# A change to a kernel

A Trainium2 kernel in Tile. Each change is traced through the code before it is run; then its result is given, and at the end why.

## The inputs

From the reference program:

~~~python
D_MODEL = 1024
BATCH = 1
SEQ = 256
DEPTH = 2
CHUNK = 64
EPS = 1e-6
GMLP_BLOCK = 128
A_HEADS = 4
A_WIDTH = D_MODEL // 2
A_HEAD_DIM = A_WIDTH // A_HEADS
POOL_WINDOWS = (2, 4, 8, 16)
B_GROUPS = len(POOL_WINDOWS)
B_WIDTH = D_MODEL // 2
B_GROUP_DIM = B_WIDTH // B_GROUPS
AB_IN_WIDTH = 2 * A_WIDTH + B_WIDTH
AB_OUT_WIDTH = A_WIDTH + B_WIDTH
RWKV_HEAD_DIM = 64
RWKV_HEADS = D_MODEL // RWKV_HEAD_DIM
DECAY_RANK = max(32, round(1.8 * D_MODEL ** 0.5 / 32) * 32)
AAA_RANK = max(32, round(1.8 * D_MODEL ** 0.5 / 32) * 32)
MV_RANK = max(32, round(1.3 * D_MODEL ** 0.5 / 32) * 32)
GATE_RANK = max(32, round(0.6 * D_MODEL ** 0.8 / 32) * 32)
GN_EPS = 64e-5
FFN_HIDDEN = ((8 * D_MODEL // 3 + 255) // 256) * 256
N_EVEN = (DEPTH + 1) // 2
N_ODD = DEPTH // 2
DEPTH_2 = 1
CONV_DIM = 1024
CONV_KERNEL = 31
N_HEADS = 8
QK_NOPE_DIM = 128
QK_ROPE_DIM = 64
V_HEAD_DIM = 128
Q_LORA_RANK = 384
KV_LORA_RANK = 256
ROPE_THETA = 10000.0
Q_BLOCK = 128
N_BRANCHES = 2
def setup_inputs(seed=0):
    out = dict(first_inputs(seed))
    for name, value in second_inputs(seed + 1).items():
        if name != "x":
            out[name + "_2"] = value
    return out
def setup_inputs(seed=0):
    import zlib
    import numpy as np
    out = dict(_drawn_inputs(seed))
    spreads = {}
    factors = {'ffn_norm': 2.889,
     'final_norm': 2.98,
     'sgu_gain': 6.13,
     'rwkv_w1': 8.0,
     'rwkv_w2': 8.0,
     'rwkv_a0': 3.2,
     'rwkv_a1': 3.386,
     'rwkv_a2': 3.439,
     'rwkv_k_k': 3.658,
     'rwkv_ln_w': 3.125,
     'rwkv_ln_b': 6.662,
     'b_ada_2': 3.875,
     'g_pre_mix_2': 7.677,
     'g_post_mix_2': 28.172,
     'g_pre_mlp_2': 24.687,
     'g_post_mlp_2': 30.048,
     'conv_b_2': 64.0,
     'conv_norm_g_2': 44.976,
     'conv_norm_b_2': 200.0,
     'q_norm_g_2': 8.0,
     'kv_norm_g_2': 8.0}
    for name, (base, spread) in spreads.items():
        noise = np.random.default_rng([zlib.crc32(name.encode()), seed]).standard_normal(out[name].shape)
        drawn = base * np.exp(spread * noise) if base else spread * noise
        out[name] = __import__('jax').numpy.asarray(drawn.astype(out[name].dtype))
    for name, factor in factors.items():
        out[name] = (out[name] * factor).astype(out[name].dtype)
    return out
~~~

## The kernel

This version passes the check below. Parts that the changes do not touch are left out, as marked.

~~~python
import math
from contextlib import ExitStack
import numpy as np
import concourse.bass as bass
import concourse.tile as tile
from concourse import mybir
F32 = mybir.dt.float32
F32R = mybir.dt.float32r
BF16 = mybir.dt.bfloat16
I32 = mybir.dt.int32
U32 = mybir.dt.uint32
AF = mybir.ActivationFunctionType
ALU = mybir.AluOpType
AX = mybir.AxisListType
P = 128
T = 256
D = 1024
KD = 8
NF = 22
NM = 32
CHT = 8
# ... lines 22 to 45 left out
    ("conv_w", 248),
]
_o = 0
for _n, _c in _PVL:
    PV[_n] = _o
    _o += _c
# ... lines 52 to 58 stand in the diff
for _n, _c in _CL:
    CST[_n] = _o
    _o += _c
NCST = _o
def consts():
    c = np.zeros((P, NCST), np.float32)
    def put(n, a):
        c[:, CST[n]:CST[n] + a.shape[1]] = a
    p = np.arange(P)
    put("ident", np.eye(P, dtype=np.float32))
    put("ones", np.ones((P, P), np.float32))
    put("bones", (p[:, None] // 64 == p[None, :] // 64).astype(np.float32))
    put("onec", np.full((P, 1), 1.0, np.float32))
# ... lines 72 to 81 stand in the diff
    r = np.ones((P, 256), np.float32)
    r[:, ::64] = 0.0
    put("reset", r)
    pm = np.zeros((P, P), np.float32)
    for m in range(P):
        if m % 64 < 32:
# ... lines 88 to 90 left out
    put("perm", pm)
    put("cmask", np.where(p[:, None] >= p[None, :], 0.0, -1e30).astype(np.float32))
    return c
def pool_counts():
    t = np.arange(16)
    return np.concatenate(
        [np.float32(w) / np.minimum(t + 1, w).astype(np.float32) for w in (2, 4, 8, 16)]
    ).astype(np.float32)[None, :]
def w_block(inputs, src):
    if isinstance(src[0], tuple):
        return np.hstack([w_block(inputs, part)[:, 0:64] for part in src])
    name, layer, r0, nr, rpad, segs = src
    w = inputs[name]
    w = w[layer]
    out = np.zeros((P, P), np.float32)
    o = 0
    for c0, n in segs:
        for q in (rpad if isinstance(rpad, tuple) else (rpad,)) if c0 is not None else ():
# ... lines 109 to 113 left out
class Weights:
# ... lines 115 to 131 left out
    def load_to(self, c):
        while self.nload <= min(c, NCH - 1):
            for _ in self.load():
                pass
    def split(self, parts=1):
# ... lines 137 to 142 left out
        hi = self.hp.tile([P, CHT * P], F32R, tag="hi", name="hi")
        lo = self.hp.tile([P, CHT * P], F32R, tag="lo", name="lo")
# ... lines 145 to 148 left out
        for i in range(parts):
            s = slice(i * n, (i + 1) * n)
            self.nc.scalar.activation(out=hi[:, s], in_=raw[:, s], func=AF.Copy)
            eng.tensor_tensor(out=lo[:, s], in0=raw[:, s], in1=hi[:, s].bitcast(F32), op=ALU.subtract)
            yield
        self.hl[c] = (hi, lo)
        self.nsplit += 1
    def split_to(self, pos):
        last = min(pos, NTILES - 1) // CHT
        while self.nsplit <= last:
            self.load_to(self.nsplit + self.ahead)
            for _ in self.split():
# ... lines 161 to 175 left out
    def take(self, srcs):
# ... lines 177 to 181 left out
        hi, lo = self.hl[q]
# ... lines 183 to 193 left out
        t = self.k.mp.tile([P, 512], F32, tag="sq" if self.parts else "acc", name="sq", bufs=2)
# ... lines 195 to 209 left out
class Kern:
    def __init__(self, ctx, tc, io, stop=None, dbg=None):
# ... lines 212 to 214 left out
        self.cp = self.pool("cst", 1)
        self.rawp = self.pool("raw", 4)
        self.hlp = self.pool("hl", 4)
        self.xp = self.pool("x", 1)
        self.mp = self.pool("mid", 3)
        self.tp = self.pool("tiny", 3)
        self.ps = self.pool("ps", 8, space=bass.MemoryType.PSUM)
        self.sp = None
        self.ws = Weights(self.nc, io["w"], self.rawp, self.hlp)
# ... lines 224 to 228 left out
    def pool(self, name, bufs, ctx=None, **k):
        return (ctx or self.ctx).enter_context(self.tc.tile_pool(name=name, bufs=bufs, **k))
    def phase(self, bufs, mids):
# ... lines 232 to 234 left out
        self.sp = self.pool(f"phase{self.nph}", bufs, ctx, reuse_waits="tile")
        return ctx
    def after(self, n, fn):
        self.later.append([n, fn])
# ... lines 239 to 257 left out
    def slot(self, name, shape=(P, KD, T), dt=F32):
        return self.sp.tile(list(shape), dt, tag="s", name=name)
    def mid(self, name, shape=(P, 512), dt=F32):
        return self.sp.tile(list(shape), dt, tag="m", name=name, bufs=self.nmid)
    def tiny(self, name, shape, dt=F32, tag="t", bufs=None):
        return self.tp.tile(list(shape), dt, tag=tag, name=name, bufs=bufs)
    def bank(self, name="ps", shape=(P, 512), dt=F32):
        return self.ps.tile(list(shape), dt, tag="ps", name=name)
    def pv(self, n, j=0, w=1):
        return self.pvt[:, PV[n] + j:PV[n] + j + w]
    def cst(self, n, w):
        return self.cstt[:, CST[n]:CST[n] + w]
    def tt(self, out, a, b, op):
        self.nc.vector.tensor_tensor(out=out, in0=a, in1=b, op=op)
    def stt(self, out, a, s, b, op0, op1, **k):
        self.nc.vector.scalar_tensor_tensor(out=out, in0=a, scalar=s, in1=b, op0=op0, op1=op1, **k)
    def ts(self, out, a, s1, s2, op0, op1=None):
        if op1 is None:
            self.nc.vector.tensor_scalar(out=out, in0=a, scalar1=s1, scalar2=None, op0=op0)
        else:
            self.nc.vector.tensor_scalar(out=out, in0=a, scalar1=s1, scalar2=s2, op0=op0, op1=op1)
    def act(self, out, a, f, **k):
        self.nc.scalar.activation(out=out, in_=a, func=f, **k)
    def mm(self, out, lhsT, rhs, start=True, stop=True):
# ... lines 282 to 289 stand in the diff
        self.act(self.tiny("wa", [P, 1], tag="n2m"), z[:, 0:1], AF.Copy)
# ... lines 291 to 298 stand in the diff
    def dump(self, name, ap):
        if name in self.dbg:
            self.nc.sync.dma_start(out=self.dbg[name], in_=ap)
    def mm3(self, out, w, x, first, last):
        (wh, wl), (xh, xl) = w, x
        self.mm(out, wh, xh, first, False)
        self.mm(out, wh, xl, False, False)
        self.mm(out, wl, xh, False, last)
    def gemm(self, X, ks, banks, epi, kouter=2):
        i = 0
        if kouter:
            grp = banks[:kouter]
            pss = [self.bank() for _ in grp]
            for ki, k in enumerate(ks):
                for b, ps in zip(grp, pss):
                    for j, src in enumerate(b):
                        w = self.ws.take([src(k)])
                        self.mm3(ps[:, j * T:(j + 1) * T], w, X(k), ki == 0 and j == 0, ki == len(ks) - 1)
            for ps in pss:
                epi(i, ps)
                i += 1
        for b in banks[kouter:]:
            ps = self.bank()
            for j, src in enumerate(b):
                for ki, k in enumerate(ks):
                    w = self.ws.take([src(k)])
                    self.mm3(ps[:, j * T:(j + 1) * T], w, X(k), ki == 0 and j == 0, ki == len(ks) - 1)
            epi(i, ps)
            i += 1
    def mm3_tok(self, pss, w, x, first, last, halves=(0, 1)):
        (wh, wl), (xh, xl) = w, x
        for tt in halves:
            s = slice(tt * P, (tt + 1) * P)
            self.mm(pss[tt], xh[:, s], wh, first, False)
            self.mm(pss[tt], xh[:, s], wl, False, False)
            self.mm(pss[tt], xl[:, s], wh, False, last)
    def gemm_tok(self, X, ks, srcs, epi):
        pss = [self.bank() for _ in range(2)]
        for ki, k in enumerate(ks):
            self.mm3_tok(pss, self.ws.take(srcs(k)), X(k), ki == 0, ki == len(ks) - 1)
        for tt in range(2):
            epi(tt, pss[tt])
    def rsqrt(self, m, shape, tag, idle=False, rows=slice(0, P)):
        n = 2
        t = self.tiny("rs_t", shape, tag=tag + "t", bufs=n)[rows]
        y = self.tiny("rs_y", shape, tag=tag + "y", bufs=n + 1)[rows]
        p = self.tp.tile(list(shape[:1]) + [16], F32, tag="rsp", name="rs_p", bufs=4)[rows, 0:shape[1]]
        self.ts(t.bitcast(U32), m.bitcast(U32), 1, None, ALU.logical_shift_right)
        self.ts(y.bitcast(I32), t.bitcast(I32), -1.0, RS_MAGIC, ALU.mult, ALU.add)
        if self.ws.share or idle:
# ... lines 349 to 353 left out
            self.ts(p, t, 0.375, -1.25, ALU.mult, ALU.add)
# ... lines 355 to 369 left out
    def table(self, f, last):
        self.act(self.tiny("wa", [P, 1], tag="n2m"), last, f, scale=0.0)
    def rsqrt_act(self, m, shape, tag):
        s = self.tiny("rs_t", shape, tag=tag + "t", bufs=2)
        y = self.tiny("rs_y", shape, tag=tag + "y", bufs=3)
        self.act(s, m, AF.Sqrt)
        self.nc.vector.reciprocal(out=y, in_=s)
# ... lines 377 to 381 left out
        ps = self.bank("sums")
# ... lines 383 to 388 left out
    def rstd(self, ps, width, eps, idle=False):
# ... lines 390 to 396 left out
        for tt in range(2):
# ... lines 398 to 402 left out
        ps = self.bank("bcps")
# ... lines 404 to 409 left out
    def split(self, hi, lo, x, scale=None):
# ... lines 411 to 413 left out
        self.act(hi, x, AF.Identity, scale=col)
        self.stt(lo, x, col, hi.bitcast(F32), ALU.mult, ALU.subtract)
    def rb(self, bc, n=2):
# ... lines 417 to 439 left out
    def main_x(self, n=T):
        return (self.xp.tile([P, KD, n], F32R, tag="xh", name="xh"),
                self.xp.tile([P, KD, n], F32R, tag="xl", name="xl"))
# ... lines 443 to 448 left out
    def gemm_fold(self, xs, srcs):
        pss = [self.bank("fold") for _ in srcs]
# ... lines 451 to 455 left out
    def ffn(self, layer, xs, sums, nxt):
        xh, xl = xs
# ... lines 458 to 491 left out
    def mixer(self, xs, sums, nxt):
        nc = self.nc
        xh, xl = xs
        X = lambda k: (xh[:, k, :], xl[:, k, :])
# ... lines 496 to 530 left out
        ss = self.tiny("ss", [P, 2], tag="vss")
# ... lines 532 to 535 left out
        psb, psv = [self.bank() for _ in range(2)], [self.bank() for _ in range(2)]
# ... lines 537 to 589 left out
        self.gemm(X, range(KD), [[lambda k, m=m: win(k, m) for m in (2 * j, 2 * j + 1)] for j in range(2)], epi_u, kouter=0)
# ... lines 591 to 601 left out
    def rwkv(self, sums, nxt):
# ... lines 603 to 607 left out
        pair = lambda name: sp.tile([P, 4112], F32, tag="pair", name=name, bufs=2)
# ... lines 609 to 644 left out
        di = lambda ms: eg[ms.start // 4][:, 2048:3072].rearrange("p (a t) -> p a t", a=4)[:, ms.start % 4:ms.start % 4 + 2, :]
        ddg = [e[:, 3072:4112].rearrange("p (m c t) -> p m c t", m=4, c=4) for e in eg]
        dd = lambda ms: ddg[ms.start // 4][:, ms.start % 4:ms.start % 4 + 2]
        two = lambda j: slice(2 * j, 2 * j + 2)
        X2 = self.sp.tile([P, 2, T], F32R, tag="gs", name="X2", bufs=1)
        def low_rank():
            z = self.mid("z", (P, 2, T))
            self.tt(z, psw.rearrange("p (x t) -> p x t", x=2), self.rb(bcs), ALU.mult)
            self.tt(z[:, 0, 1:T], z[:, 0, 1:T], z[:, 1, 0:T - 1], ALU.add)
            up = slice(64, 128)
            self.act(z[up, 1, :], z[0:64, 0, :], AF.Tanh)
            for i in range(2):
                v = z[up, 1 - i, :]
                hi = self.sp.tile([P, T], F32R, tag="tb", name="tb", bufs=2)
                self.act(hi[up, :], v, AF.Copy)
                self.act(X2[0:64, i, :], v, AF.Copy)
                self.tt(X2[up, i, :], v, hi[up, :].bitcast(F32), ALU.subtract)
        def decay_rate(i, j):
# ... lines 663 to 671 left out
            if i == 0:
                o = flat(S(two(j)))
                self.ts(o, o, 1.0, None, ALU.add)
        def run_sums(j):
            for m in range(2):
                o = S(two(j))[:, m, :]
                nc.vector.tensor_tensor_scan(out=o, data0=self.cst("reset", 256), data1=o,
                                             initial=0.0, op0=ALU.mult, op1=ALU.add)
        hb = self.tiny("hb", [P, 3, KD], tag="hb", bufs=1)
        w0h, a0h = hb[:, 0, :], hb[:, 1, :]
        self.ts(hb[:, 0:2, :].rearrange("p a k -> p (a k)"), self.pv("w0", 0, 16), 0.5, None, ALU.mult)
        ka, ika = hb[:, 2, :], self.tiny("ika", [P, KD], tag="ika")
        self.ts(ka, self.pv("k_a", 0, 8), 0.5, None, ALU.mult)
        self.ts(ika, self.pv("k_a", 0, 8), -0.5, 1.0, ALU.mult, ALU.add)
        xr = self.main_x()
        xk = self.slot("xk")
        psr = [self.bank("r") for _ in range(4)]
        ws.share = 0.0
        for k in range(KD):
            hn_tile(k)
            t = self.mid("xm", (P, T))
# ... lines 693 to 710 left out
        BK = [self.slot("BK", (P, 4, 4, 2, 64)) for _ in range(2)]
        AR = [self.slot("AR", (P, 4, 4, 2, 64)) for _ in range(2)]
        rk = self.slot("rk")
        c4 = lambda ap: ap.rearrange("p a (c t) -> p a c t", c=4)
        arv = lambda X, j, x: X[j // 2][:, 2 * j % 4:2 * j % 4 + 2, :, x, :]
        dC = self.tiny("dC", [P, KD, 4], tag="dC")
        def decays(j):
            ms = two(j)
            nc.vector.memset(dd(ms)[:, :, :, 0:1], 1.0)
            self.act(dd(ms)[:, :, :, 1:65], c4(S(ms)), AF.Exp, scale=-0.5 * DEC)
            self.act(flat(di(ms)), flat(S(ms)), AF.Exp, scale=0.5 * DEC)
            self.tt(arv(AR, j, 1), psr[j].rearrange("p (a c t) -> p a c t", a=2, c=4), dd(ms)[:, :, :, 1:65], ALU.mult)
            for m in range(2):
                self.act(rk[:, 2 * j + m, :], half(psr[j], m), AF.Copy, scale=self.pv("r_k", 2 * j + m))
# ... lines 725 to 731 stand in the diff
            for m in range(2):
                self.act(kku[:, m, :], half(ps, m), AF.Copy, scale=self.pv("k_k", 2 * j + m))
            for m in range(2):
                self.act(u[:, m, :], av(ms)[:, m, :], AF.Identity, scale=ka[:, 2 * j + m:2 * j + m + 1],
                         bias=ika[:, 2 * j + m:2 * j + m + 1])
            sq = self.mid("sqk", (P, 2, T))
            self.act(flat(sq), flat(kku), AF.Square)
            self.stt(arv(AR, j, 0), c4(kku), -1.0, dd(ms)[:, :, :, 0:64], ALU.mult, ALU.mult)
            t, kp = self.mid("t", (P, 2, T)), self.mid("kp", (P, 2, T))
            self.stt(t, av(ms), 1.0, kku, ALU.add, ALU.mult)
            self.tt(arv(BK, j, 0), c4(t), c4(di(ms)), ALU.mult)
            self.tt(flat(kp), ps, flat(u), ALU.mult)
            self.tt(arv(BK, j, 1), c4(kp), c4(di(ms)), ALU.mult)
# ... lines 745 to 765 stand in the diff
        def key_half(g, between):
            pss = [self.bank("k") for _ in range(2)]
            for kk in range(4):
                w = ws.take_whole([full("rwkv_w_k", 0, k, m * P) for k in (2 * kk, 2 * kk + 1) for m in range(4 * g, 4 * g + 4)])
                for i, k in enumerate((2 * kk, 2 * kk + 1)):
                    for m in range(4):
                        self.mm(half(pss[m // 2], m), w[4 * i + m], xk[:, k, :], k == 0 and m % 2 == 0, k == KD - 1)
                between(kk)
            psk[2 * g], psk[2 * g + 1] = pss
        def between0(kk):
            decays(kk)
# ... lines 777 to 783 stand in the diff
            for i in range(4):
                for par in range(2):
                    q = slice(64 * par, 64 * par + 64)
# ... lines 787 to 793 stand in the diff
        def by_tokens(g, cs):
            for c in cs:
                ps = self.bank("bkt")
                for i in range(4):
# ... lines 798 to 814 stand in the diff
            ps = self.bank("cf")
# ... lines 816 to 825 stand in the diff
                            cf[:, tt, 8:16].unsqueeze(2).to_broadcast([P, 8, 64]), ALU.mult)
                    continue
# ... lines 828 to 839 stand in the diff
            n, w = 31 - s, s + 1
            t = sp.tile([P, T], F32, tag="tb", name="tb", bufs=2)
            tv = t[:, 0:n * w].rearrange("p (a b) -> p a b", a=n)
            h = [(0, n)] if n * w < 100 else [(0, n // 2), (n // 2, n)]
            for a, b in h:
                self.tt(tv[:, a:b, :], Ab[:, s + 1 + a:s + 1 + b, s:s + 1].to_broadcast([P, b - a, w]),
                        Xb[:, s:s + 1, 0:w].to_broadcast([P, b - a, w]), ALU.mult)
            for a, b in h:
                o = Xb[:, s + 1 + a:s + 1 + b, 0:w]
# ... lines 849 to 862 left out
        psv = [[None, None] for _ in range(2)]
        def values(n):
            for tt in range(2):
                psv[tt][n] = self.bank("v")
            for k in range(KD):
# ... lines 868 to 870 left out
                for tt in range(2):
                    self.mm(psv[tt][n], xv[:, k, tt * P:(tt + 1) * P], wt[:, 512 * (k % 2):512 * (k % 2) + 512], k == 0, k == KD - 1)
# ... lines 873 to 885 left out
        ABX = self.slot("ABX", (P, 2, 32, 32))
        Ab, Xb = ABX[:, 0], ABX[:, 1]
        nc.gpsimd.memset(Xb, 0.0)
        v0, v1, ga = values(0), values(1), gates()
        next(v0)
        for j in (2, 3):
            sqs[j] = keys(j)
        next(v0)
        by_problems(0)
        next(v0)
        scores(0, 1)
# ... lines 897 to 911 stand in the diff
            psg = next(ga)
        gm = self.mid("gm")
        gmt = gm[:, 0:448].rearrange("p (t c) -> p t c", t=2)
        self.act(gmt[:, :, 0:P], psg[:, 0:320].rearrange("p (t c) -> p t c", t=2)[:, :, 0:P], AF.Tanh, scale=0.5)
        for tt in range(2):
            self.act(gmt[:, tt, P:224].rearrange("p (a b) -> p a b", a=3),
                     psg[:, tt * 160 + P:tt * 160 + 160].unsqueeze(1).to_broadcast([P, 3, 32]), AF.Tanh, scale=0.5)
        self.table(AF.Sqrt, gmt[:, 1, 223:224])
        gh = sp.tile([P, 512], F32R, tag="gs", name="gh", bufs=1)
        gl = self.mp.tile([P, T], F32R, tag="bc", name="gl", bufs=2)
        def gate_turn():
            ps = self.bank("gt")
            for tt in range(2):
                self.tr(ps[:, tt * P:(tt + 1) * P], gmt[:, tt, 0:P], P)
                self.tr(ps[0:96, T + tt * P:T + (tt + 1) * P], gmt[:, tt, P:224], P)
            z = self.mid("gz")
            for q, o in ((slice(0, P), slice(0, T)), (slice(0, 96), slice(T, 2 * T))):
                self.ts(z[q, o], ps[q, o], 0.5, 0.5, ALU.mult, ALU.add)
                self.act(gh[q, o], z[q, o], AF.Copy)
            self.tt(gl, z[:, 0:T], gh[:, 0:T].bitcast(F32), ALU.subtract)
            q, o = slice(32, 64), slice(T, 2 * T)
            self.tt(gh[q, o], z[q, o], gh[q, o].bitcast(F32), ALU.subtract)
        for g in range(2):
            for cs in ((0, 1), (2, 3)):
                next(v0)
# ... lines 937 to 1004 stand in the diff
            heads = lambda ap: ap.rearrange("p (a b) -> p a b", b=64)
            va = self.tiny("va", [P, 16], tag="gv", bufs=2)
            for gs in ((0, 1),) if tt == 0 else ((0,), (1,)):
                o = slice(8 * gs[0], 8 * gs[-1] + 8)
                for g in gs:
                    nc.vector.tensor_reduce(out=va[:, 8 * g:8 * g + 8], in_=heads(sq[g]), axis=AX.X, op=ALU.add)
                self.ts(va[:, o], va[:, o], 1.0 / 64, GN_EPS, ALU.mult, ALU.add)
                rs = self.rsqrt_act(va[:, o], [P, 8 * len(gs)], f"g{8 * len(gs)}")
                for g in gs:
                    yv = heads(yn[tt][:, g * 512:(g + 1) * 512])
                    r = rs[:, 8 * (g - gs[0]):8 * (g - gs[0]) + 8]
                    eng[g].tensor_tensor(out=yv, in0=yv, in1=r.unsqueeze(2).to_broadcast([P, 8, 64]), op=ALU.mult)
        def turn(tt, j):
            ts = slice(tt * P, (tt + 1) * P)
            ps = self.bank("yt")
            for i in range(2):
                m = 2 * j + i
                self.tr(ps[:, i * P:(i + 1) * P], yn[tt][:, m * P:(m + 1) * P], P)
            t = self.mid("yt", (P, 2, P)) if tt == 0 else None
            for i in range(2):
                o, iv, g = rk[:, 2 * j + i, ts], ps[:, i * P:(i + 1) * P], self.pv("ln_w", 2 * j + i)
                if tt == 0:
                    self.act(t[:, i, :], iv, AF.Copy, scale=g)
                else:
                    self.stt(o, iv, g, o, ALU.mult, ALU.add)
            if tt == 0:
                o = rk[:, 2 * j:2 * j + 2, ts]
                nc.gpsimd.tensor_tensor(out=o, in0=o, in1=t, op=ALU.add)
        W = self.xp.tile([P, 16, 64], F32, tag="xh", name="W")
# ... lines 1034 to 1040 stand in the diff
                self.mm(ps[rows(par), vcol(i)], AR[g][rows(par), i, c, x, :], old[rows(par), 4 * g + i, :],
# ... lines 1042 to 1051 stand in the diff
                ov, iv = o[0:64, 8 * g + par:8 * g + 8:2, :], ps[rows(par), 0:256].rearrange("p (a b) -> p a b", a=4)
                if par == 0:
                    nc.vector.tensor_copy(out=ov, in_=iv)
                else:
                    self.act(ov, iv, AF.Copy)
        Wn = removals(0)
        for c in range(4):
            uv = UV[c // 2][:, c % 2, :]
            uvh = uv.rearrange("p (a b) -> p a b", a=16)
            old, st = sts[:, (c + 1) % 2], sts[:, c % 2]
            Wp = Wn
            with self.tc.high_priority():
                for g in range(2):
                    if c:
                        by_state(g, c, 0, Wp[g], old, False)
                    copy_out(W, g, Wp[g])
# ... lines 1068 to 1074 stand in the diff
                    for i, par in ips:
                        self.mm(ps[rows(par), vcol(i)], BK[g][:, i, c, par, :], uv[:, vcol(8 * g + 2 * i + par)])
                    gs4 = slice(4 * g, 4 * g + 4)
                    o, iv = st[:, gs4, :], ps[:, 0:256].rearrange("p (a b) -> p a b", a=4)
                    dcb = dC[:, gs4, c:c + 1].to_broadcast([P, 4, 64])
                    if c:
                        self.tt(o, iv, old[:, gs4, :], ALU.add)
# ... lines 1082 to 1087 stand in the diff
            yh = yn[c // 2].rearrange("p (a b) -> p a b", a=16)
            for g in range(2):
                ps = self.bank("Y")
# ... lines 1091 to 1097 stand in the diff
                    sq = [self.mid("gsq") for _ in range(2)]
                for par in range(2):
                    ov = yh[y0:y0 + 64, 8 * g + par:8 * g + 8:2, :]
                    iv = ps[rows(par), 0:256].rearrange("p (a b) -> p a b", a=4)
                    if par == 0:
                        nc.vector.tensor_copy(out=ov, in_=iv)
# ... lines 1104 to 1110 stand in the diff
                for j in range(4):
                    turn(0, j)
        w0 = ws.take([("rwkv_g2", 0, 0, P, 0, ((m * P, P),)) for m in range(KD)])
        w1 = ws.take([("rwkv_g2", 0, P, 32, (0, 32, 64), ((m * P, P),)) for m in range(KD)])
        nc.gpsimd.tensor_copy(out=w1[0][64:96, :], in_=w1[1][64:96, :])
        gf = [self.bank("g2") for _ in range(4)]
        def gated(j):
            turn(1, j)
            for ms in ((slice(0, 1), slice(1, 2)) if j == 0 else (slice(2 * j, 2 * j + 2),)):
                o = flat(rk[:, ms, :])
                self.tt(o, o, gf[j][:, (ms.start - 2 * j) * T:(ms.stop - 2 * j) * T], ALU.mult)
                self.split(flat(yx[0][:, ms, :]), flat(yx[1][:, ms, :]), o)
        for m in range(KD):
            c = slice(m * P, (m + 1) * P)
# ... lines 1125 to 1130 stand in the diff
        nx = nxt()
        ws.share = 0.0
        self.gemm(XX(yx), range(KD), pairs("rwkv_w_o"), self.residual_epi(*nx))
        return nx
    def ada_setup(self):
        nc = self.nc
        self.cb = self.ap.tile([P, D], F32, tag="cb", name="cb", bufs=1)
        nc.sync.dma_start(out=self.cb, in_=self.io["c"].partition_broadcast(P))
        self.act(self.cb, self.cb, AF.Silu)
        if not hasattr(self, "mod"):
            self.mod = self.cp.tile([P, 48], F32, tag="mod", name="mod")
        def step(j):
            t = self.ap.tile([P, D], F32, tag="ada", name="ada", bufs=2)
# ... lines 1144 to 1146 left out
    def ada_done(self):
        self.tt(self.mod, self.mod, self.pv("b_ada", 0, 48), ALU.add)
        m = self.mod
        gs = self.cp.tile([P, 32], F32, tag="gs", name="gs")
# ... lines 1151 to 1157 left out
    def modulate(self, k, xs, scol, bc, shift):
        t = self.mid("mod", (P, T,), F32)
        xh, xl = xs[0][:, k, 0:T], xs[1][:, k, 0:T]
        self.stt(t, self.h[:, k, :], scol, bc, ALU.mult, ALU.mult)
        self.act(xh, t, AF.Identity, bias=shift[:, k:k + 1])
        self.stt(xl, t, shift[:, k:k + 1], xh.bitcast(F32), ALU.add, ALU.subtract)
    def rope_tables(self):
        nc = self.nc
        pi = self.cst("reset", T).bitcast(I32)
        ang = self.mid("ang", (P, T,), F32)
        nc.vector.tensor_copy(out=ang, in_=pi)
        self.ts(ang, ang, self.cst("invf", 1), None, ALU.mult)
        rope = self.slot("rope", (P, 2, T))
# ... lines 1171 to 1173 left out
        for j, ph in ((0, 0.25), (1, 0.0)):
            k = self.mid("k", (P, T,), F32)
            r = rope[:, j, :]
            self.ts(k, ang, 1.0 / (2.0 * math.pi), ph, ALU.mult, ALU.add)
            self.ts(k, k, MAGIC, MAGIC, ALU.add, ALU.subtract)
# ... lines 1179 to 1182 left out
            if j == 0:
                self.ts(r, r, math.pi / 2, None, ALU.add)
            self.ts(r, r, 3.141592, -3.141592, ALU.min, ALU.max)
# ... lines 1186 to 1188 left out
    def mixer2(self, xs, sums, nxt):
# ... lines 1190 to 1195 left out
        cmask = self.slot("cmask", (P, 2, P), BF16)
        nc.vector.tensor_copy(out=cmask[:, 0, :], in_=self.cst("cmask", 128))
        nc.vector.tensor_copy(out=cmask[:, 1, :], in_=self.cst("ident", 128))
        lat = {}
        def stats():
            ps1, ps2 = sums[0].done(), sums[1].done()
            m = self.tiny("m14", [P, 4], tag="n4m")
            self.ts(m[:, 2:4], ps1[:, 0:2], 1.0 / D, EPS, ALU.mult, ALU.add)
            self.ts(m[:, 0:2], ps2[:, 0:2], 1.0 / D, None, ALU.mult)
# ... lines 1205 to 1216 left out
        X = lambda k: (xs[0][:, k, 0:T], xs[1][:, k, 0:T])
        NFOLD = 3
        pss = self.gemm_fold(xs, [lambda k, m=m, j=j: win(k, j * 1024 + m * P) for m in range(NFOLD) for j in range(2)])
# ... lines 1220 to 1264 left out
        for i, ps in enumerate(pss):
# ... lines 1266 to 1275 left out
        self.gemm(X, range(KD), [[lambda k, c=c: win(k, c) for c in (2048, 2176)],
                                 [lambda k, c=c: win(k, c) for c in (2304, 2432)],
                                 [lambda k: win(k, 2560), kr_src]], epi_lat, kouter=2)
# ... lines 1279 to 1303 left out
        self.gemm(X, range(KD), [[lambda k, m=m: win(k, m * P), lambda k, m=m: win(k, 1024 + m * P)] for m in range(NFOLD, 8)],
                  epi_glu, kouter=0)
# ... lines 1306 to 1308 left out
        def copied(dst, scale=1.0):
            return lambda j, ps: self.act(dst[:, 2 * j:2 * j + 2, :], v2(ps), AF.Copy, scale=scale)
# ... lines 1311 to 1422 left out
        ch, cl = self.new_x("c")
# ... lines 1424 to 1439 left out
        def ln4():
            rb = self.bcast(ln["r"])
            for j in range(4):
                ms = slice(2 * j, 2 * j + 2)
# ... lines 1444 to 1459 left out
        def epi_m(j, ps):
            t = self.mid("ya", (P, 2, T,), F32)
            ms = slice(2 * j, 2 * j + 2)
# ... lines 1463 to 1469 left out
    def post(self, X, ks, banks, gcol, xs, xcol, sums):
        pss = {}
# ... lines 1472 to 1498 left out
    def mlp(self, xs, sums):
# ... lines 1500 to 1503 left out
        src = lambda m: (lambda k: full("w_mlp_in_2", 0, k, m * P))
# ... lines 1505 to 1510 left out
        NFOLD = 6
        pss = self.gemm_fold(xs, [src(m) for m in range(NFOLD)])
# ... lines 1513 to 1517 left out
        for m, ps in enumerate(pss):
# ... lines 1519 to 1537 left out
        for tt in range(2):
# ... lines 1539 to 1543 left out
        ss = self.tiny("fs", [P, 2, 3], tag="fs")
# ... lines 1545 to 1566 left out
        pss = [self.bank() for _ in range(3)]
# ... lines 1568 to 1594 left out
        self.cstt = self.cp.tile([P, NCST], F32, tag="cst", name="cstt")
# ... lines 1596 to 1600 left out
        for _ in self.ws.load(2):
# ... lines 1602 to 1689 left out
def layout(inputs, order):
    i = {k: np.asarray(v) for k, v in inputs.items()}
    pv = np.zeros((P, NPV), np.float32)
    def put(n, v):
        c = _cols(v)
        pv[:, PV[n]:PV[n] + c.shape[1]] = c
# ... lines 1696 to 1714 left out
    for n, src in enumerate(order):
# ... lines 1716 to 1749 left out
~~~

## The check

Each version is built for the chip and then run in the instruction-level simulator with its race detector on. The run must end, and the outputs must be finite and agree with the reference within bounds. A version can fail by a data race, a semaphore race, a deadlock, NaN or inf, wrong values, a read of memory that it has not written, or a refusal by the build. The simulator fills memory that was never written with NaN and refuses most reads of bytes that still belong to an earlier tile. Tile gives a tile its slot at its first write; tiles of one tag take their slots in the order in which the code first writes them, while other ready work may be reordered; a deadlock over slots is found when the kernel is built.

## Change 1, to the kernel above

~~~diff
--- before.py
+++ after.py
@@ -52,7 +52,7 @@
 NPV = _o
 CST = {}
 _CL = [
-    ("ident", 128), ("ones", 128), ("onec", 1), ("bones", 128), ("invf", 1), ("hind", 128),
+    ("ident", 128), ("ones", 128), ("onec", 1), ("bones", 128), ("invf", 1), ("hwin", 64),
     ("tri", 128), ("reset", 256), ("perm", 128), ("cmask", 128),
 ]
 _o = 0
@@ -72,10 +72,9 @@
     ex = (np.arange(0, 64, 2, dtype=np.float32) / np.float32(64)).astype(np.float32)
     invf = (np.float32(1.0) / np.power(np.float32(10000.0), ex).astype(np.float32)).astype(np.float32)
     put("invf", invf[p % 32][:, None])
-    hi = np.zeros((P, 8, 16), np.float32)
-    for m in range(8):
-        hi[p, m, 2 * m + p // 64] = 1.0
-    put("hind", hi.reshape(P, 128))
+    hi = np.zeros((P, 64), np.float32)
+    hi[p, 32 + p // 64] = 1.0
+    put("hwin", hi)
     s = (p % 64)[:, None]
     t = (p % 64)[None, :]
     put("tri", np.where(p[None, :] < 64, s < t, s <= t).astype(np.float32))
@@ -282,8 +281,6 @@
         self.nc.tensor.matmul(out=out, lhsT=lhsT, rhs=rhs, start=start, stop=stop, skip_group_check=True)
     def tr(self, out, a, n, p0=0):
         self.nc.tensor.transpose(out, a, self.cst("ident", 128)[p0:p0 + n, p0:p0 + n])
-    def turn(self, out, a, rows):
-        self.mm(out, a, self.cst("ident", 128)[rows, rows])
     def warm(self):
         z = self.mp.tile([P, T], F32, tag="dg", name="warm", bufs=1).bitcast(BF16)
         self.nc.gpsimd.memset(z, 0.0)
@@ -291,8 +288,8 @@
         ps = self.bank("warm")
         for _ in range(10):
             self.mm(ps, z[:, 0:P], z)
-    def busy(self, n):
-        o = self.cst("ones", 128).bitcast(BF16)
+    def busy(self, n, src=None):
+        o = (self.cst("ones", 128) if src is None else src[:, 0:P]).bitcast(BF16)
         ps = self.bank("busy")
         for _ in range(n):
             self.mm(ps[:, 0:T], o[:, 0:P], o)
@@ -725,7 +722,7 @@
             nc.vector.tensor_copy(out=dC[:, ms, :], in_=dd(ms)[:, :, :, 64])
         psk = {}
         kps = {}
-        ssps = []
+        pdps = []
         def keys(j):
             ms, ps = two(j), psk[j]
             u, kku = self.mid("u", (P, 2, T)), self.mid("kku", (P, 2, T))
@@ -745,21 +742,17 @@
             kps[j] = kp
             return sq
         def squares(j, sq):
-            if not ssps:
-                ssps.append(self.bank("ssps"))
+            if not pdps:
+                pdps.append(self.bank("pd"))
             for m in range(2):
                 mm = 2 * j + m
-                self.mm(ssps[0][0:16, 0:T], self.cst("hind", 128)[:, mm * 16:(mm + 1) * 16], sq[:, m, :], mm == 0, mm == 7)
+                for b in range(2):
+                    q = 64 * (mm // 4) + 32 * b
+                    for c in range(4):
+                        o = 8 * c + 2 * (mm % 4)
+                        self.mm(pdps[0][q:q + 32, 0:32], self.cst("hwin", 64)[:, 32 - o:64 - o],
+                                sq[:, m, 64 * c + 32 * b:64 * c + 32 * b + 32], mm % 4 == 0 and c == 0, mm % 4 == 3 and c == 3)
         pd = self.tiny("pd", [P, 32], tag="pd")
-        def norms():
-            ss = self.mid("ss16", (16, T))
-            self.ts(ss, ssps[0][0:16, 0:T], 1e-24, 2.0, ALU.max, ALU.mult)
-            for b in range(2):
-                for g in range(2):
-                    for c in range(4):
-                        p0 = 64 * g + 32 * b + 8 * c
-                        nc.sync.dma_start(out=pd[p0:p0 + 8, :],
-                                          in_=ss[8 * g:8 * g + 8, c * 64 + b * 32:c * 64 + b * 32 + 32])
         def rkk(j):
             o = flat(rk[:, two(j), :])
             self.tt(o, o, flat(kps.pop(j)), ALU.mult)
@@ -777,7 +770,7 @@
             for k in (2 * kk, 2 * kk + 1):
                 mix(3, k, xv[:, k, :])
         xv, xg = [self.xp.tile([P, KD, T], F32, tag=t, name=n) for t, n in (("xh", "xv"), ("xl", "xg"))]
-        SC = [pair("SC")[:, 0:4096].rearrange("p (i x t) -> p i x t", i=32, x=2) for _ in range(2)]
+        SC = [pair("SC")[:, 0:4096].rearrange("p (x t i) -> p x t i", i=32, x=2) for _ in range(2)]
         tri = self.cst("tri", 128)
         def scores(c, g):
             pss = [self.bank("sce"), self.bank("sco")]
@@ -787,7 +780,7 @@
                     self.mm(pss[par][:, i * P:(i + 1) * P], BK[g][q, i, c, :, :].rearrange("p a t -> p (a t)"),
                             AR[g][q, i, c, :, :].rearrange("p a t -> p (a t)"))
             for par in range(2):
-                o = SC[g][:, 8 * c + par:8 * c + 8:2, :, :].rearrange("p a x t -> p a (x t)")
+                o = SC[g][:, :, :, 8 * c + par:8 * c + 8:2].rearrange("p x t a -> p a (x t)")
                 iv = pss[par].rearrange("p (a t) -> p a t", a=4)
                 msk = tri.unsqueeze(1).to_broadcast([P, 4, P])
                 self.tt(o, iv, msk, ALU.mult)
@@ -798,17 +791,21 @@
                     self.tr(ps[:, i * P:(i + 1) * P], BK[g][:, i, c, :, :].rearrange("p a t -> p (a t)"), P)
                 self.act(BK[g][:, :, c, :, :], ps.rearrange("p (i a t) -> p i a t", i=4, a=2), AF.Copy)
         def by_problems(g):
-            for e in range(2):
-                ps = self.bank("rb")
-                for i in range(16):
-                    for b in range(2):
-                        q = slice(32 * b, 32 * b + 32)
-                        self.turn(ps[q, i * 32:(i + 1) * 32], SC[g][q, :, 0, 32 * b + 16 * e + i], q)
-                o = Ab[64 * g:64 * g + 64, 16 * e:16 * e + 16, :].rearrange("p a b -> p (a b)")
-                if e == 0 and g == 1:
-                    nc.vector.tensor_copy(out=o, in_=ps[0:64, :])
-                else:
-                    self.act(o, ps[0:64, :], AF.Copy)
+            ps = self.bank("rb")
+            for b in range(2):
+                for e in range(8):
+                    o = 32 * b + 4 * e
+                    self.mm(ps[:, b * T + 32 * e:b * T + 32 * e + 32],
+                            SC[g][:, 0, o:o + 4, :].rearrange("p t h -> p (t h)"), self.cst("ident", 128)[:, 32 * b:32 * b + 32])
+            for q in range(4):
+                for b in range(2):
+                    p0 = 64 * g + 32 * b
+                    o = Ab[p0:p0 + 32, q:32:4, :]
+                    iv = ps[32 * q:32 * q + 32, b * T:b * T + T].rearrange("p (a s) -> p a s", a=8)
+                    if g == 1 and q % 2:
+                        nc.vector.tensor_copy(out=o, in_=iv)
+                    else:
+                        self.act(o, iv, AF.Copy)
         ip = self.tiny("ip", [P, 32], tag="pd")
         cf = self.tiny("cf", [P, 2, 16], tag="cf", bufs=3)
         def coefs():
@@ -816,10 +813,11 @@
             for tt in range(2):
                 for m in range(KD):
                     self.mm(ps[:, 16 * tt + 2 * m:16 * tt + 2 * m + 2], rk[:, m, tt * P:(tt + 1) * P],
-                            self.cst("hind", 128)[:, 0:2])
+                            self.cst("hwin", 64)[:, 32:34])
             self.act(cf.rearrange("p a b -> p (a b)"), ps[:, 0:32], AF.Copy)
+        bos = {}
         def bonus(n):
-            bo = self.hlp.tile([P, 2, 512], F32, tag=("hi", "lo")[n], name="bo")
+            bo = bos[n] = self.hlp.tile([P, 2, 512], F32, tag=("hi", "lo")[n], name="bo")
             for tt in range(2):
                 if n:
                     self.tt(bo[:, tt, :].rearrange("p (a b) -> p a b", a=8), psv[tt][n].rearrange("p (a b) -> p a b", a=8),
@@ -828,12 +826,13 @@
                 for hh in range(8):
                     q = slice(64 * hh, 64 * hh + 64)
                     self.act(bo[:, tt, q], psv[tt][n][:, q], AF.Copy, scale=cf[:, tt, hh:hh + 1])
+        def bonus_turn(n):
             for j in (2 * n, 2 * n + 1):
                 ps = self.bank("bon")
                 for m in (2 * j, 2 * j + 1):
                     for tt in range(2):
                         o = (m % 2) * T + tt * P
-                        self.tr(ps[:, o:o + P], bo[:, tt, (m % 4) * P:(m % 4 + 1) * P], P)
+                        self.tr(ps[:, o:o + P], bos[n][:, tt, (m % 4) * P:(m % 4 + 1) * P], P)
                 for m in (2 * j, 2 * j + 1):
                     self.act(rk[:, m, :], half(ps, m), AF.Identity, bias=self.pv("ln_b", m))
         def solve(s):
@@ -897,15 +896,19 @@
         for j in (2, 3):
             squares(j, sqs[j])
         scores(1, 1)
-        norms()
+        self.ts(pd, pdps[0][:, 0:32], 1e-24, 2.0, ALU.max, ALU.mult)
+        nc.vector.reciprocal(out=ip, in_=pd)
+        nc.vector.tensor_copy(out=Xb.rearrange("p a b -> p (a b)")[:, 0:1024:33], in_=ip)
         scores(2, 1)
         scores(3, 1)
         for j in (2, 3):
             rkk(j)
-        nc.vector.reciprocal(out=ip, in_=pd)
-        nc.vector.tensor_copy(out=Xb.rearrange("p a b -> p (a b)")[:, 0:1024:33], in_=ip)
+        def divided(g):
+            q = slice(64 * g, 64 * g + 64)
+            self.tt(Ab[q], Ab[q], ip[q].unsqueeze(2).to_broadcast([64, 32, 32]), ALU.mult)
+        divided(0)
         by_problems(1)
-        self.tt(Ab, Ab, ip.unsqueeze(2).to_broadcast([P, 32, 32]), ALU.mult)
+        divided(1)
         for s in range(31):
             solve(s)
         for _ in range(4):
@@ -937,68 +940,93 @@
                 by_tokens(g, cs)
         next(v0)
         coefs()
-        for i in range(8):
-            next(v1)
-            if i == 3:
-                bonus(0)
         self.dump("Xb", ABX)
         UV = [self.slot("UV", (P, 2, 1024)) for _ in range(2)]
         for u in UV:
             nc.gpsimd.memset(u[0:64, :, :], 0.0)
-        def copied(o, iv, g):
-            if g == 0:
+        ms, mv = self.tiny("ms", [P, 2, 16], tag="cf", bufs=3), self.tiny("mv", [P, 4, 16], tag="mv", bufs=1)
+        def means(n):
+            for tt in range(2):
+                nc.vector.tensor_reduce(out=ms[:, tt, 8 * n:8 * n + 8], in_=psv[tt][n].rearrange("p (a b) -> p a b", a=8),
+                                        axis=AX.X, op=ALU.add)
+        def upper(n):
+            for c in range(4):
+                o, iv = UV[c // 2][64:128, c % 2, n * 512:(n + 1) * 512], psv[c // 2][n][64 * (c % 2):64 * (c % 2) + 64, :]
+                self.act(o, iv, AF.Copy)
+        def copied(o, iv, e):
+            if e % 2 == 0:
                 nc.vector.tensor_copy(out=o, in_=iv)
             else:
                 self.act(o, iv, AF.Copy)
-        X1 = self.xp.tile([64, 2, 32, 32], F32, tag="xl", name="X1")
-        for e in range(4):
+        X1 = self.xp.tile([P, 2, 32, 32], F32, tag="xl", name="X1")
+        nc.gpsimd.memset(X1, 0.0)
+        block = lambda b: self.cst("ident", 128).rearrange("p (g b h) -> p b g h", g=2, b=2)[:, b]
+        by_col = lambda ps, q: ps[32 * q:32 * q + 32, :].rearrange("p (e a) -> p a e", e=8)
+        def first_block():
+            ps = self.bank("x1")
+            for e in range(8):
+                for q in range(4):
+                    self.mm(ps[32 * q:32 * q + 32, 64 * e:64 * e + 64], Xb[:, :, 4 * e + q], block(0))
+            for q in range(4):
+                copied(X1[0:32, :, :, q:32:4].rearrange("p g h e -> p (g h) e"), by_col(ps, q), q)
+        def blocks(b):
             ps = self.bank("xt")
-            for i in range(8):
+            for e in range(8):
+                self.mm(ps[:, 64 * e:64 * e + 64], Xb[:, 4 * e:4 * e + 4, :].rearrange("p t s -> p (t s)"), block(b))
+            return ps
+        def blocks_out(b, ps):
+            for q in range(4):
                 for g in range(2):
-                    self.turn(ps[32 * g:32 * g + 32, i * 64:(i + 1) * 64], Xb[64 * g:64 * g + 64, 8 * e + i, :], slice(64 * g, 64 * g + 64))
-            for b in range(2):
-                for g in range(2):
-                    copied(SC[g][32 * b:32 * b + 32, :, 0, 32 * b + 8 * e:32 * b + 8 * e + 8],
-                           ps[32 * g:32 * g + 32, :].rearrange("p (i b c) -> p b c i", i=8, b=2)[:, b], g)
-            if e % 2 == 0:
-                ps1 = self.bank("x1")
-            for i in range(8):
-                for g in range(2):
-                    o = (8 * (e % 2) + i) * 32
-                    self.turn(ps1[32 * g:32 * g + 32, o:o + 32], Xb[64 * g:64 * g + 32, :, 8 * e + i], slice(64 * g, 64 * g + 32))
-            if e % 2:
-                for g in range(2):
-                    copied(X1[0:32, g, :, 8 * e - 8:8 * e + 8], ps1[32 * g:32 * g + 32, :].rearrange("p (i c) -> p c i", i=16), g)
-        for e in range(2):
+                    copied(SC[g][32 * b:32 * b + 32, 0, 32 * b + q:32 * b + 32:4, :],
+                           ps[32 * q:32 * q + 32, :].rearrange("p (e g h) -> p g e h", e=8, g=2)[:, g], g)
+        Q = {}
+        rows = lambda par: slice(64 * par, 64 * par + 64)
+        def below(cp):
+            ps = self.bank("q")
+            for i in range(16):
+                for par in range(2):
+                    g, ch = i // 8, 16 * cp + 2 * (i % 8) + par
+                    self.mm(ps[64 * par + 32:64 * par + 64, 32 * i:32 * i + 32], SC[g][:, 0, 32:64, ch], X1[:, g, ch, :])
+            for par in range(2):
+                copied(Q[0][32:64, :, 16 * cp + par:16 * cp + 16:2, :],
+                       ps[64 * par + 32:64 * par + 64, :].rearrange("p (g a t) -> p g a t", g=2, a=8), par)
+        def corner(cp):
+            ps = self.bank("x21")
+            for i in range(16):
+                for par in range(2):
+                    g, ch = i // 8, 16 * cp + 2 * (i % 8) + par
+                    self.mm(ps[64 * par:64 * par + 32, 32 * i:32 * i + 32], Q[0][:, g, ch, :], SC[g][:, 0, 32:64, ch])
             for g in range(2):
-                ps = self.bank("q")
-                for i in range(16):
-                    ch = 16 * e + i
-                    self.mm(ps[32:64, i * 32:(i + 1) * 32], SC[g][0:32, ch, 0, 32:64], X1[0:32, g, ch, :])
-                copied(X1[32:64, g, 16 * e:16 * e + 16, :].rearrange("p a b -> p (a b)"), ps[32:64, :], g)
-        ms, mv = self.tiny("ms", [P, 2, 16], tag="cf", bufs=3), self.tiny("mv", [P, 4, 16], tag="mv", bufs=1)
-        for tt in range(2):
-            for n in range(2):
-                nc.vector.tensor_reduce(out=ms[:, tt, 8 * n:8 * n + 8], in_=psv[tt][n].rearrange("p (a b) -> p a b", a=8),
-                                        axis=AX.X, op=ALU.add)
+                for par in range(2):
+                    copied(SC[g][0:32, 0, 32:64, 16 * cp + par:16 * cp + 16:2].rearrange("p t a -> p a t"),
+                           ps[64 * par:64 * par + 32, T * g:T * g + T].rearrange("p (a t) -> p a t", a=8), par)
+        for i in range(4):
+            next(v1)
+            if i == 1:
+                bonus(0)
+                upper(0)
+                means(0)
+        first_block()
+        xt = [blocks(b) for b in (1, 0)]
+        Q[0] = self.slot("Q", (P, 2, 32, 32))
+        nc.gpsimd.memset(Q[0], 0.0)
+        blocks_out(1, xt[0])
+        next(v1)
+        next(v1)
+        below(0)
+        next(v1)
+        below(1)
+        next(v1)
+        blocks_out(0, xt[1])
+        corner(0)
+        means(1)
         for c in range(4):
             self.act(mv[64:128, c, :], ms[64 * (c % 2):64 * (c % 2) + 64, c // 2, :], AF.Copy, scale=-1.0 / 64)
-        for c in range(4):
-            for n in range(2):
-                o, iv = UV[c // 2][64:128, c % 2, n * 512:(n + 1) * 512], psv[c // 2][n][64 * (c % 2):64 * (c % 2) + 64, :]
-                self.act(o, iv, AF.Copy)
-        for e in range(2):
-            for g in range(2):
-                ps = self.bank("x21")
-                for i in range(16):
-                    ch = 16 * e + i
-                    self.mm(ps[0:32, i * 32:(i + 1) * 32], X1[32:64, g, ch, :], SC[g][32:64, ch, 0, 32:64])
-                copied(SC[g][0:32, 16 * e:16 * e + 16, 0, 32:64], ps[0:32, :].rearrange("p (a b) -> p a b", a=16), g)
+        upper(1)
         for c in range(4):
             o = UV[c // 2][64:128, c % 2, :].rearrange("p (a b) -> p a b", a=16)
             nc.gpsimd.tensor_tensor(out=o, in0=o, in1=mv[64:128, c, :].unsqueeze(2).to_broadcast([64, 16, 64]), op=ALU.add)
         bonus(1)
-        gate_turn()
         yn = [self.hlp.tile([P, 1024], F32, tag=t, name="yn") for t in ("hi", "lo")]
         yx = self.new_x("yx")
         def gn(tt, sq, eng):
@@ -1034,7 +1062,6 @@
         sts = self.xp.tile([P, 2, KD, 64], F32, tag="xl", name="st")
         nc.gpsimd.memset(W[64:128, :, :], 0.0)
         vcol = lambda hh: slice(hh * 64, (hh + 1) * 64)
-        rows = lambda par: slice(64 * par, 64 * par + 64)
         ips = [(i, par) for i in range(4) for par in range(2)]
         def by_state(g, c, x, ps, old, first):
             for i, par in ips:
@@ -1042,10 +1069,11 @@
                         first and i == 0, False)
         def removals(c):
             pss = [self.bank("W") for _ in range(2)]
+            q = slice(64, P) if c == 0 else slice(0, P)
             for g in range(2):
                 for i, par in ips:
-                    self.mm(pss[g][rows(par), vcol(i)], SC[g][:, 8 * c + 2 * i + par, 0, :],
-                            UV[c // 2][:, c % 2, vcol(8 * g + 2 * i + par)], i == 0, c == 0)
+                    self.mm(pss[g][rows(par), vcol(i)], SC[g][q, 0, :, 8 * c + 2 * i + par],
+                            UV[c // 2][q, c % 2, vcol(8 * g + 2 * i + par)], i == 0, c == 0)
             return pss
         def copy_out(o, g, ps):
             for par in range(2):
@@ -1068,7 +1096,7 @@
                 for g in range(2):
                     ps = self.bank("U")
                     for i, par in ips:
-                        self.mm(ps[rows(par), vcol(i)], SC[g][:, 8 * c + 2 * i + par, 0, :], W[:, 8 * g + 2 * i + par, :])
+                        self.mm(ps[rows(par), vcol(i)], SC[g][:, 0, :, 8 * c + 2 * i + par], W[:, 8 * g + 2 * i + par, :])
                     copy_out(uvh, g, ps)
                 for g in range(2) if c < 3 else ():
                     ps = self.bank("S")
@@ -1082,6 +1110,8 @@
                         self.tt(o, o, dcb, ALU.mult)
                     else:
                         self.tt(o, iv, dcb, ALU.mult)
+            if c == 0:
+                corner(1)
             if c < 3:
                 Wn = removals(c + 1)
             y0 = 64 * (c % 2)
@@ -1091,7 +1121,7 @@
                 if c:
                     by_state(g, c, 1, ps, old, True)
                 for i, par in ips:
-                    self.mm(ps[rows(par), vcol(i)], SC[g][:, 8 * c + 2 * i + par, 1, :], uv[:, vcol(8 * g + 2 * i + par)],
+                    self.mm(ps[rows(par), vcol(i)], SC[g][:, 1, :, 8 * c + 2 * i + par], uv[:, vcol(8 * g + 2 * i + par)],
                             c == 0 and i == 0, True)
                 o = yn[c // 2][y0:y0 + 64, g * 512:(g + 1) * 512]
                 if c % 2 == 0 and g == 0:
@@ -1104,7 +1134,11 @@
                     else:
                         self.act(ov, iv, AF.Copy)
                 self.act(sq[g][y0:y0 + 64], o, AF.Square)
+            if c == 0:
+                bonus_turn(0)
+                bonus_turn(1)
             if c == 1:
+                gate_turn()
                 gn(0, sq, (nc.gpsimd, nc.gpsimd))
             elif c == 3:
                 gn(1, sq, (nc.vector, nc.gpsimd))
@@ -1125,6 +1159,7 @@
             self.mm3(half(gf[m // 2], m), (w0[0][:, c], w0[1][:, c]), (gh[:, 0:T], gl), m % 2 == 0, False)
             self.mm(half(gf[m // 2], m), w1[0][0:96, c], gh[0:96, T:2 * T], False, True)
             if m == 6:
+                self.busy(10, sq[1])
                 gated(0)
         for j in range(1, 4):
             gated(j)
~~~

### Trace

1. Hunks in order.
   - The constant `hind` (128 columns) becomes `hwin` (64).
   - The method `turn` goes, and `busy` gains `src`.
   - `squares` accumulates straight into a bank "pd", and `norms` with its DMAs goes.
   - `SC` becomes `[P, x=2, t=64, i=32]`, with `scores` and `by_problems` following it.
   - `coefs` uses `hwin`. `bonus` is cut into `bonus` and `bonus_turn`.
   - The `ip` scaling becomes `divided(g)`.
   - The `X1`, block and corner code is rewritten with a new slot `Q`. The value copies are spread out.
   - `removals(0)` reads rows 64:128. `corner(1)`, `bonus_turn` and `gate_turn` move into the chunk loop. `busy(10, sq[1])` is added.

2. Does the window stay in 64 columns? `o = 8 * c + 2 * (mm % 4)` runs from 0 (columns 32:64) to 30 (columns 2:34). The ones at 32 and 33 land on window columns o and o+1. For mm=5, c=2, b=1: q=96, o=18, so rows 114 and 115 result. The removed DMA put `ss` rows 10 and 11 at p0=64+32+16=112, offsets 2 and 3, also 114 and 115. Columns 64c+32b agree.

3. Do the start flags clear each other? Each (g,b) owns one quadrant. `mm % 4 == 0 and c == 0` is its first matmul, and the 15 others accumulate. The Trainium skill's PSUM page gives the zero region as the bank times the quadrants written, so four groups in one bank are independent. All use K=128, so one row tile writes the bank. Position 96 is a legal column tile.

4. `norms` removed: its DMA wrote `pd`. Now `self.ts(pd, pdps[0][:, 0:32], ...)` writes all 128x32 before `reciprocal` reads it. `Xb`'s diagonal comes after its Pool memset, and Tile orders the overlap. `divided(0)` needs `Ab[0:64]` from `by_problems(0)` and `ip`; both precede it. `divided(1)` follows `by_problems(1)`.

5. `scores`: the x stride is 2048 = 64*32, so `(x t)` merges with stride 32. Output, `iv` and `msk` are all [128,4,128]. Over c and par all 32 channels are written in every row.

6. `by_problems`: out row is 32*t+h, and the column 256b+32e+s holds SC[32b+s, 0, 32b+4e+t, h]. The copy for q sends it to Ab[64g+32b+h, 4e+q, s]. For e=7, q=3 that is t=31. The removed code had the same map. K=128 now reads every row against the identity, and step 5 covers those writes, so the added products are zero times finite.

7. `first_block`: the output is Xb[64g+h, t, 4e+q] at row 32q+t, column 64e+32g+h. `by_col` gives [32,64,8], matching `X1[0:32, :, :, q:32:4]` with (g h) merged at stride 32. The moving operand `block(0)` is [P,2,32] with steps 64 and 1 against a 64-column output. Counts agree at 64, and a stepped moving pattern is expressible; the Trainium skill does not say that the ranks must match.

8. `blocks_out`: row 32q+s, column 64e+32g+h goes to SC[32b+s, 0, 32b+4e+q, h], the old placement. `below` contracts over 128 rows. X1 rows 32:128 are zero from `nc.gpsimd.memset(X1, 0.0)`, so only A12 times X1 remains. It lands at rows 32:64 or 96:128, column 32i. The middle trip i=9, par=1, cp=0 is g=1, ch=3, and the copy reads g=1, a=1, giving ch 1+2=3. `corner` contracts Q (zero outside rows 32:64) with SC columns 32:64. Its product is the old X21.

9. Is `Q` one slot too many? BK 2, AR 2, rk, ABX and UV 2 make eight of tag "s", with Q the ninth. The phase's count is in left-out lines. `first_block` and both `blocks` calls are ABX's last readers and stand before Q's memset, so ABX can give its slot without depending on Q. That rules out a cycle through ABX; `yx` is written only after the loop.

10. Banks: v1 holds two, v0 two until `bonus(0)`, `upper(0)`, `means(0)`. After that come x1, xt twice, and one q or x21: six with v1's pair. `next(v1)` totals 4+2+1+1=8, as before. X1's last reader `below(1)` precedes `sts` in tag "xl", and the last `next(v1)` precedes W in "xh".

11. `removals(0)` drops UV rows 0:64, which were zero. Chunks 1 to 3 use all rows, with rows 0:64 zeroed by the memset. `corner(0)` fixes channels 0 to 15 for c=0,1. `corner(1)` comes before chunks 2 and 3 read 16 to 31.

12. Deferred readers: `bo` keeps one `hi` and one `lo` slot of four until c=0, and `bonus_turn` needs neither `yn` nor later weights. `rk` is read by `coefs` earlier and used by `turn(0, j)` at c=3, after `bonus_turn`. `gm` now lives beside the first `gsq` pair; `gz` follows the transposes that free `gm`. `gh` is ready before `mm3(half(gf...))`. The prefetched weight splits on those tags are left out.

13. `self.busy(10, sq[1])`: sq[1] is fully written by c=2 (rows 0:64) and c=3 (rows 64:128). Its first 128 fp32 columns viewed as BF16 make 256. Do they hold odd patterns? The low half of an fp32 square is arbitrary, and about one in 256 has an all-ones exponent, so the bank "busy" very likely receives NaN. Nothing reads that bank. Its next user begins with `start=True`, which overwrites; in `gemm` the j=0 start clears the whole bank before j=1 writes. So the value cannot reach an output, though a check on every intermediate would see it.

14. Forecast: index maps, clears and lifetimes close. The riskiest new access is `busy(10, sq[1])`. It closes for the outputs because no line reads that bank before a start overwrites it; the printed check asks finiteness of outputs. NaN on the way is the first alternative, then slot pressure or an operand refusal. A pass is the likelier result.

Verdict before the run: it passes the check (chance of passing: 62 in 100).

### Result

The version produced NaN or inf.

~~~text
NonfiniteError: gsq_5035 has 59 nan elements, 0.1800537109375%
~~~

## Trying a fix

Step 13 found it. The 59 NaN are 0.18005 percent of 32768, exactly the 128 x 256 BF16 view of `sq[1]`, named `gsq`, so the operand itself is refused. A repair can read finite BF16 patterns from `sq[1]` and keep the matmuls dependent on it.

~~~diff
--- before.py
+++ after.py
@@ -290,5 +290,5 @@
             self.mm(ps, z[:, 0:P], z)
     def busy(self, n, src=None):
-        o = (self.cst("ones", 128) if src is None else src[:, 0:P]).bitcast(BF16)
+        o = self.cst("ones", 128).bitcast(BF16) if src is None else src[:, 0:T].bitcast(BF16)[:, 1:2 * T:2]
         ps = self.bank("busy")
         for _ in range(n):
~~~

The odd BF16 elements are the high halves of fp32 squares: sign, whole exponent and top mantissa bits, hence finite whenever the square is. The view still has 256 columns, within the 512 written of `sq[1]`, and the wait on it stays. The new risk is an operand with step 2 starting 2 bytes off a word, though it is element-aligned. A later wrong value hidden by this stop is possible; the build and slots already passed. Chance of passing: 86 in 100.

The patched version passed the check.

The run confirms that reading odd BF16 elements of `sq[1]` ends the NaN, and that the step of 2 is accepted; the patched version was not run on a chip. The patch cures the fault that the check reports: no NaN pattern is formed. It changes no output value, since no line reads the bank "busy" with either view. It keeps the ten matmuls, their 256 moving columns and the wait on `sq[1]`. It gives up only the low halves and reads fp32 columns 0:256 instead of 0:128. The printed code shows no second `src` caller.

## Why change 1 failed

The rule that decides the case comes from the message: a NaN in an operand as a plain (not transposing) matmul reads it stops the run, even where the tile is finite as fp32 and no line reads the product. Before the change `busy` viewed only `"ones"`, and the fp32 constant 1.0 has a zero low half.

On a chip (not run) the products would stay in a bank that no line reads, and a later `start=True` overwrites there, as the Trainium skill's PSUM page states for `first_mm`. Only the checker objects.

The trace in hindsight. Step 13 reached the defect: it quoted `self.busy(10, sq[1])`, counted 256 bf16 columns and estimated one low half in 256. It then followed the value only to the bank "busy" and dropped it because nothing reads that bank.

Step 14 turned this into a pass with "the printed check asks finiteness of outputs". That assumed, without testing, that operands go unexamined, although the printed check lists NaN or inf as a failure and step 13 itself had said that a check on every intermediate would see it.

Finishing the estimate would have shown how certain the event was: about 64 all-ones exponents among 16384 low halves, all but about one in 128 of them NaN, in an operand that ten matmuls read. The contrast between `"ones"` and computed squares stood in the diff.

The index maps of steps 2 and 5 to 8 and the lifetimes of steps 9, 10 and 12 are untouched in the patched version, which passed.

To carry over. When a filler matmul is pointed from a constant to computed fp32 data through a bf16 bitcast, count the low halves that decode as NaN; under this check an operand's NaN fails the run even when no line reads the product.
